# A change to a kernel

A Trainium2 kernel in raw Bass. Each change is traced through the code before it is run; then its result is given, and at the end why.

## The inputs

From the reference program:

~~~python
D_MODEL = 1024
BATCH = 1
SEQ = 512
DEPTH = 2
GRID_W = 64
CTX_LEN = 256
CHUNK = 64
EPS = 1e-6
N_MOD = 6
HY_WIDTH = D_MODEL // 4
HY_ORDER = 2
HY_SHORT = 3
HY_EMB = 33
HY_HIDDEN = 64
HY_FAST_DECAY = 0.3
HY_SLOW_DECAY = 1.5
HY_TARGET = 1e-2
GDN_HEADS = D_MODEL // 256
GDN_DK = 128
GDN_DV = 128
GDN_SHORT = 3
RET_HEADS = D_MODEL // 256
RET_DK = 64
RET_DV = 64
ROPE_BASE = 10000.0
MIX_WIDTH = HY_WIDTH + GDN_HEADS * GDN_DV + RET_HEADS * RET_DV
FFN_HIDDEN = ((8 * D_MODEL + 3 * 256 - 1) // (3 * 256)) * 256
IN_SIZES = (
    3 * HY_WIDTH,
    2 * GDN_HEADS * GDN_DK + GDN_HEADS * GDN_DV,
    GDN_HEADS * GDN_DV,
    2 * GDN_HEADS,
    2 * GDN_HEADS,
    RET_HEADS * RET_DK,
    RET_HEADS * RET_DK,
    RET_HEADS * RET_DV,
    RET_HEADS * RET_DV,
)
IN_WIDTH = sum(IN_SIZES)
kernel_name = 'hybrid_hyena_gdn_retention_dit'
~~~

The reference program's inputs, by name, type and shape:

~~~text
x: float32 [1, 512, 1024]
c: float32 [1, 1024]
ctx: float32 [1, 256, 1024]
c_ctx: float32 [1024]
mod_w: float32 [2, 1024, 6144]
mod_b: float32 [2, 6144]
norm1_g: float32 [2, 1024]
w_in: float32 [2, 1024, 3856]
hy_conv_w: float32 [2, 3, 768]
hy_conv_b: float32 [2, 768]
hy_f_w1: float32 [2, 33, 64]
hy_f_b1: float32 [2, 64]
hy_f_freq1: float32 [2, 64]
hy_f_w2: float32 [2, 64, 64]
hy_f_b2: float32 [2, 64]
hy_f_freq2: float32 [2, 64]
hy_f_w3: float32 [2, 64, 1024]
hy_bias: float32 [2, 2, 256]
gdn_conv_w: float32 [2, 3, 1536]
gdn_a_log: float32 [2, 2, 4]
gdn_dt_bias: float32 [2, 2, 4]
gdn_norm_g: float32 [2, 128]
ret_decay_logit: float32 [2, 2, 4]
w_out: float32 [2, 1024, 1024]
norm2_g: float32 [2, 1024]
ffn_w_in: float32 [2, 1024, 5632]
ffn_w_out: float32 [2, 2816, 1024]
final_norm_g: float32 [1024]
~~~

## The kernel

This version passes the check below. Parts that the changes do not touch are left out, as marked.

~~~python
import math
from contextlib import ExitStack
import numpy as np
import concourse.bass as bass
from concourse import mybir
F32 = mybir.dt.float32
BF16 = mybir.dt.bfloat16
F32R = mybir.dt.float32r
ALU = mybir.AluOpType
ACT = mybir.ActivationFunctionType
P = 128
D = 1024
DC = D // P
CTX = 256
LAT = 512
TOK = CTX + LAT
DEPTH = 2
FF = 2816
FC = FF // P
HYW = 256
HEADS = 4
# ... lines 22 to 24 left out
SEG = {"ctx": (0, CTX), "lat": (CTX, LAT)}
BLK = 2048
RING = 3
HY_COL, QKV_COL, Z_COL, AB_COL = 0, 768, 2304, 2816
RQ_COL, RK_COL, RV_COL, RG_COL = 2832, 3088, 3344, 3600
N_MODB, N_OUTB, N_FIB, N_FOB = 24, 4, FC, 2 * DC
IN_BLOCKS = [HY_COL, HY_COL + 256, HY_COL + 512, RQ_COL, RK_COL, RV_COL, RG_COL] \
    + [QKV_COL + 256 * i for i in range(6)] + [Z_COL, Z_COL + 256]
N_INB = len(IN_BLOCKS)
MODB, N1G, N2G, FNG = 0, 48, 56, 64
HCW, HCB, GCW, GNG = 72, 90, 96, 132
ALOG, DTB, RLOG, EPSC, EPSQ = 136, 144, 152, 160, 161
NPAR = 164
# ... lines 38 to 44 stand in the diff
PI_IN = 3.1415925
WORK = 22528
W_TAB, W_K, W_CONV, W_RAW, W_TOK = 0, 8192, 14336, 17408, 19724
W_RQK, W_RV, W_RC, W_ROPE, W_D, W_DT, W_P = 0, 3072, 4608, 8576, 9600, 12672, 14208
W_RM = 17280
W_QKV, W_G, W_GRAW, W_GSQ = 0, 9216, 9216, 9216 + 3 * 772
# ... lines 51 to 55 left out
    def did(self, key=None):
        self.n += 1
        if key is not None:
            self.values[(self.name, key)] = self.n
        return self.sem, 1
    def at(self, *key):
        return self.sem, self.values.get((self.name, key[0] if len(key) == 1 else key), 1)
def backbone(nc, values, tokens, cond, weights, w_ab, layer_params, filter_params, mats, level_masks,
             tab_lat, tab_ctx, win_lat, win_ctx, zpos, ret_tab, rope_tab, out):
    with ExitStack() as stack:
        def sb(name, shape, dt=F32):
            return stack.enter_context(nc.sbuf_tensor(name, shape, dt))
        def semaphore(name):
            return stack.enter_context(nc.semaphore(name))
        xT = sb("xT", [P, DC, TOK])
        ring = sb("ring", [P, RING, BLK])
        tmp_at = nc.sbuf_base
        tmp = sb("tmp", [P, 4, 512])
        area = nc.sbuf_base
        hT = sb("hT", [P, DC, TOK])
        mix = sb("mix", [P, DC, TOK])
        work = sb("work", [P, WORK])
        def over(name, shape, at):
            return nc.alloc_sbuf_tensor_at(name, shape, F32R, offset=area + 4 * at)
        hid = [over("hid_hi", [P, FC, LAT], DC * 2 * LAT), over("hid_lo", [P, FC, LAT], DC * 2 * LAT + FC * LAT)]
        hmod = [over("hmod_hi", [P, DC, LAT], 0), over("hmod_lo", [P, DC, LAT], DC * LAT)]
# ... lines 82 to 88 stand in the diff
                    nc.alloc_sbuf_tensor_at("in_lo", [P, 2, DC * P], F32R, offset=tmp_at)]
        mat = sb("mat", [P, 8, P])
        lev = sb("lev", [P, 2, P + 64 * (NLEV - 1)], BF16)
        par = sb("par", [P, NPAR])
        wab = sb("wab", [P, DC * 16])
# ... lines 94 to 98 left out
        rstd = sb("rstd", [P, TOK])
        gs = sb("gs", [P, 10, CHUNKS, 8])
        lam = sb("lam", [P, 4, 8])
# ... lines 102 to 107 stand in the diff
            v = work[:, at:at + n]
            if len(shape) == 2:
                return v.rearrange("p (a b) -> p a b", b=shape[1])
            if len(shape) == 3:
                return v.rearrange("p (a b c) -> p a b c", b=shape[1], c=shape[2])
            return v
        ident = mat[:, IDENT, :]
        ones = mat[:, ONES, :]
        eps = par[:, EPSC:EPSC + 1]
        epsq = par[:, EPSQ:EPSQ + 1]
        landed = [semaphore(f"weights_landed_{i}") for i in range(RING)]
# ... lines 119 to 126 left out
        S = {(e, p): Steps(semaphore(f"{e}_{p}_steps"), f"{e}_{p}", values) for e in engines for p in PARTS}
# ... lines 128 to 136 left out
        def stages():
            for l in range(DEPTH):
# ... lines 139 to 151 left out
                yield "out", l
                for seg in (("lat", "ctx") if l == 0 else ("lat",)):
                    yield "norm2_" + seg, l
                    yield "ffn_in_" + seg, l
                    yield "ffn_out_" + seg, l
            yield "final", DEPTH - 1
        ORDER = list(stages())
        def chained(stage):
            return stage.startswith("ffn_in")
        def before(stage):
            i = ORDER.index(stage)
            return ORDER[i - 1] if i else None
        N_LAYER = N_MODB + N_INB + N_OUTB + N_FIB + N_FOB
        OFFSET = {"mod": 0, "in": N_MODB, "out": N_MODB + N_INB, "fi": N_MODB + N_INB + N_OUTB,
                  "fo": N_MODB + N_INB + N_OUTB + N_FIB}
        STREAM, POSITION = [], {}
        for l_ in range(DEPTH):
# ... lines 169 to 172 left out
            for s_ in (("lat", "ctx") if l_ == 0 else ("lat",)):
                for part, count in (("fi", N_FIB), ("fo", N_FOB)):
                    for i in range(count):
                        POSITION[l_, part + "_" + s_, i] = len(STREAM)
                        STREAM.append(N_LAYER * l_ + OFFSET[part] + i)
        def block_no(l, part, i):
            return POSITION[l, part, i]
        PIECES = [(n, m) for l_ in range(DEPTH)
                  for part, first, count in [("mod", 0, N_MODB), ("in", 7, N_INB), ("out", 0, N_OUTB)]
                  + [(p_ + "_" + s_, 0, c_)
                                                          for s_ in (("lat", "ctx") if l_ == 0 else ("lat",))
                                                          for p_, c_ in (("fi", N_FIB), ("fo", N_FOB))]
                  for n in (POSITION[l_, part, i] for i in range(first, count)) for m in range(2)]
        PIECE = {p_: q for q, p_ in enumerate(PIECES)}
        OF_MOD = {POSITION[l_, "mod", i] for l_ in range(DEPTH) for i in range(N_MODB)}
        OF_IN = {POSITION[l_, "in", i] for l_ in range(DEPTH) for i in range(7, N_INB)}
        OF_ROWS = {POSITION[l_, "fo_" + s_, i] for l_ in range(DEPTH)
                   for s_ in (("lat", "ctx") if l_ == 0 else ("lat",)) for i in range(N_FOB)}
        def piece(q):
# ... lines 192 to 198 stand in the diff
                raw = ring[:, n % RING, P * k0:P * k1].rearrange("p (k c) -> p k c", c=P)
            else:
                k0, k1 = 0, DC
                raw = ring[:, n % RING, :].rearrange("p (k c) -> p k c", k=DC)[:, :, P * m:P * m + P]
            parts = [w[:, q % 2, 0:P * (k1 - k0)].rearrange("p (k c) -> p k c", c=P)
                     for w in (in_parts if n in OF_IN else wpart)]
            return n, k0, k1 - k0, raw, parts
        def wait_block(eng, n):
            eng.wait_ge(landed[n % RING], 16 * (n // RING + 1))
        def segs(l, both=False):
            return ["lat", "ctx"] if (l == 0 or both) else ["lat"]
# ... lines 210 to 251 left out
        def units_of(l, c):
            at = sum(len(segs(l, both=(k >= 4))) for k in range(c))
            return list(enumerate(segs(l, both=(c >= 4)), at))
        def squares():
# ... lines 256 to 265 stand in the diff
            return 1 - n if n < 2 else CHUNKS + 1 - n
        def need_o(l, n):
            return l < DEPTH - 1 or n >= 2
        def flat(v):
            return v.rearrange("p h c -> p (h c)")
        def group(d):
# ... lines 272 to 276 left out
            for i, k in enumerate(("S", "Sgl")):
                o = 3072 + (2 * d + i) * 512
                g[k] = hTf[:, o:o + 512].rearrange("p (h c) -> p h c", c=P)
            return g
# ... lines 281 to 288 stand in the diff
            return v.unsqueeze(2).broadcast_to([P, HEADS, P])
        def all_heads(m):
            return m.unsqueeze(1).broadcast_to([P, HEADS, P])
# ... lines 292 to 295 left out
        block = stack.enter_context(nc.Block())
        @block.sync
        def _(sp):
# ... lines 299 to 301 left out
            for n, at in enumerate(STREAM):
                if n == 2 * RING:
                    sp.dma_start(xT[:, :, :], tokens).then_inc(tokens_in, 16)
                if n >= RING:
                    if (n - RING, 1) in PIECE:
                        sp.wait_ge(*S["vector", "proj"].at("lo", PIECE[n - RING, 1]))
                    else:
                        sp.wait_ge(*S["tensor", "proj"].at("block", n - RING))
                sp.dma_start(ring[:, n % RING, :], weights[at, :, :]).then_inc(landed[n % RING], 16)
            sp.wait_ge(*S["vector", "proj"].at("final", 7))
            sp.dma_start(out, hT[:, :, CTX:TOK]).then_inc(stored, 16)
            sp.wait_ge(stored, 16)
        @block.tensor
        def _(pe):
            T = S["tensor", "proj"]
            V = S["vector", "proj"]
            A = S["scalar", "proj"]
            def mod(l):
# ... lines 320 to 329 left out
                for b in range(N_MODB):
# ... lines 331 to 333 left out
                    for m in range(2):
                        q = PIECE[n, m]
                        k0, kc, parts = piece(q)[1], piece(q)[2], piece(q)[4]
# ... lines 337 to 343 left out
                        mm.then_inc(*T.did(("piece", q)))
# ... lines 345 to 352 left out
            def norm(name, l, sgs):
                for s in sgs:
                    t0, w = SEG[s]
                    for k in range(DC):
                        pe.wait_ge(*A.at(name, l, s, "sq", k))
                        sq = norm_area(name, s)[:, k, :]
                        mm = pe.matmul(ps[:, 0 if s == "lat" else 1, 0:w], ones, sq,
                                       start=(k == 0), stop=(k == DC - 1))
                    mm.then_inc(*T.did((name, l, s)))
            def product(name, l, item, m, n, s, src, kc, free, cols=None):
                t0, w = SEG[s]
                bank = item % 3 + (0 if s == "lat" else 3)
                if free is not None:
                    pe.wait_ge(*free)
                wv = ring[:, n % RING, :].rearrange("p (k c) -> p k c", c=256)
                for k in range(kc):
                    mm = pe.matmul(ps[:, bank, 0:w], wv[:, k, P * m:P * m + P], src[:, k, t0:t0 + w],
                                   start=(k == 0), stop=(k == kc - 1))
                mm.then_inc(*T.did((name, l, item, s)))
            def columns(name, l, part, blocks, sgs_of, src, evac, kc=DC, between=None):
                item = 0
                for b in blocks:
                    n = block_no(l, part, b)
                    wait_block(pe, n)
                    for m in range(2):
                        ss = sgs_of(item)
                        for s in ss:
                            free = evac(item - 3, s) if item >= 3 and s in sgs_of(item - 3) else None
                            product(name, l, item, m, n, s, src, kc, free)
                        if m == 1:
                            T.values[(T.name, ("block", n))] = T.n
                        if between is not None:
                            between(item)
                        item += 1
            def hy_proj(l):
                columns("hy", l, "in", range(0, 3), lambda i: segs(l), hT,
                        lambda i, s: A.at("hy", l, i, s))
            def ret_proj(l):
                both = lambda i: segs(l, both=(i in (2, 3)))
# ... lines 392 to 406 left out
                for m in range(2):
                    for s in segs(l):
                        item = 4 + m
                        free = A.at("ret", l, item - 3, s) if s in both(item - 3) else None
# ... lines 411 to 413 left out
                def between(i):
                    if i == 1:
                        gate_sums(l)
                    if 3 <= i < 11:
                        head_norm(l, i - 3)
# ... lines 419 to 432 left out
            def split_product(q, out_, src, k_at, start=True, stop=True, made=None):
                n, k0, kc, raw, parts = piece(q)
                for i, (a, b) in enumerate(((1, 0), (0, 1), (0, 0))):
                    for k in range(kc):
                        if made is not None and i < 2:
                            pe.wait_ge(*made[b](k))
                        mm = pe.matmul(out_, parts[a][:, k, :], src(b, k_at + k), start=(start and i == 0 and k == 0),
                                       stop=(stop and i == 2 and k == kc - 1))
                return mm
            def out_proj(l):
                for item in range(DC):
                    q = PIECE[block_no(l, "out", item // 2), item % 2]
                    pe.wait_ge(*V.at("lo", q))
                    for s in segs(l):
# ... lines 447 to 449 left out
                        split_product(q, ps[:, item % 3 + (0 if s == "lat" else 3), 0:w],
                                      lambda b, k: mixp[b][:, k, t0:t0 + w], 0,
                                      made=(lambda k: A.at("mix_hi", l, k), lambda k: V.at("mix_lo", l, k))
# ... lines 453 to 455 left out
            def ffn_in(l, s):
                w = SEG[s][1]
                for item in range(2 * FC):
                    q = PIECE[block_no(l, "fi_" + s, item // 2), item % 2]
                    pe.wait_ge(*V.at("lo", q))
                    if item >= 6:
                        pe.wait_ge(*(V if item % 2 else A).at("fi", l, s, item - 6))
                    split_product(q, ps[:, item % 6, 0:w], lambda b, k: hmod[b][:, k, 0:w], 0,
                                  made=(lambda k: A.at("h_hi", l, s, k), lambda k: V.at("h_lo", l, s, k))
                                  if item == 0 else None)\
                        .then_inc(*T.did(("fi", l, s, item)))
                    T.values[(T.name, ("piece", q))] = T.n
            def ffn_out(l, s):
                w = SEG[s][1]
                for item in range(DC):
                    for part in range(4):
                        q = PIECE[block_no(l, "fo_" + s, 2 * item + part // 2), part % 2]
                        pe.wait_ge(*V.at("lo", q))
                        if part == 0 and item >= 6:
                            pe.wait_ge(*V.at("fo", l, s, item - 6))
                        split_product(q, ps[:, item % 6, 0:w], lambda b, k: hid[b][:, k, 0:w],
                                      11 * (part // 2) + piece(q)[1], start=(part == 0), stop=(part == 3))\
                            .then_inc(*T.did(("fo", l, s, item, part)))
                        T.values[(T.name, ("piece", q))] = T.n
            TH, VH, AH, GH = (S[e, "hyena"] for e in engines)
            def filters(l, s):
# ... lines 482 to 506 left out
                pe.wait_ge(tables_in, tables_count(("mod" if s == "lat" else "filter_ctx"), l))
# ... lines 508 to 520 stand in the diff
                tab = tables(s)
                conv = wk(W_CONV, 4, TOK)
                tok = wk(W_TOK, 4, 512)
# ... lines 524 to 564 left out
            def retention(l):
                rqk = wk(W_RQK, 4, TOK)
                rv = wk(W_RV, CHUNKS, 256)
                pr = wk(W_P, 6, 512)
                pe.wait_ge(tables_in, tables_count("ret_proj", l))
                for c in range(4):
# ... lines 571 to 580 stand in the diff
                for s, h, chunks in ret_work(l):
                    t0, w = SEG[s]
# ... lines 583 to 603 left out
                for s in segs(l):
# ... lines 605 to 611 left out
                    for p in range(2):
                        oc, cc, sq, rs = ret_out(s, p)
# ... lines 614 to 617 left out
            TG, VG, AG, GG = (S[e, "gdn"] for e in engines)
            def gate_sums(l):
# ... lines 620 to 627 left out
                mm.then_inc(*TG.did((l, "gc")))
            def head_norm(l, c):
                for u, s in units_of(l, c):
# ... lines 631 to 634 left out
                        pe.wait_ge(*AG.at(l, "sqrt", u - 2))
# ... lines 636 to 644 stand in the diff
                G = [group(d) for d in range(2)]
# ... lines 646 to 651 left out
                def decay(n, d):
# ... lines 653 to 657 left out
                    four(bank(d, 0), lambda h: G[d]["Ag"][:, h, :], lambda h: mat[:, GT if d == 0 else LT, :])\
                        .then_inc(*TG.did((l, n, d, "dec")))
                def gram(n, d):
                    cs = slice(P * chunk_of(n, d), P * chunk_of(n, d) + P)
                    pe.wait_ge(*AG.at(l, n, d, "dec"))
                    four(bank(d, 0), lambda h: qkv[:, 4 + h, cs], lambda h: qkv[:, 4 + h, cs])\
                        .then_inc(*TG.did((l, n, d, "G")))
                def scores(n, d):
                    cs = slice(P * chunk_of(n, d), P * chunk_of(n, d) + P)
                    pe.wait_ge(*VG.at(l, n, d, "L"))
                    if need_o(l, n):
                        four(bank(d, 0), lambda h: qkv[:, h, cs], lambda h: qkv[:, 4 + h, cs])\
                            .then_inc(*TG.did((l, n, d, "A")))
# ... lines 671 to 691 left out
                for n in range(CHUNKS + 1):
# ... lines 693 to 745 left out
                    for i in range(1, NLEV):
                        part, ahead = between.get(i, (None, 0))
                        for d in range(2):
# ... lines 749 to 754 left out
                            mm.then_inc(*TG.did((l, n, d, "P", i)))
                        if part and n + ahead < CHUNKS:
                            part(n + ahead, 0)
                        for d in range(2):
# ... lines 759 to 766 left out
                            mm.then_inc(*TG.did((l, n, d, "XP", i)))
                        if part and n + ahead < CHUNKS:
                            part(n + ahead, 1)
# ... lines 770 to 783 stand in the diff
                if stage == "mod":
                    mod(l)
                elif stage == "norm1":
                    norm("norm1", l, ["lat", "ctx"])
# ... lines 788 to 816 left out
        def _(act):
            T, V, A, G = (S[e, "proj"] for e in engines)
            TH, VH, AH, GH = (S[e, "hyena"] for e in engines)
            TR, VR, AR, GR = (S[e, "ret"] for e in engines)
            TG, VG, AG, GG = (S[e, "gdn"] for e in engines)
# ... lines 822 to 878 left out
            def gdn_proj(l):
# ... lines 880 to 888 left out
                for k in range(DC):
                    act.activation(hpart[0][:, k, :], hT[:, k, :], ACT.Copy).then_inc(*A.did(("hT_hi", l, k)))
# ... lines 891 to 914 left out
                        silu(11)
# ... lines 916 to 923 stand in the diff
                    split_hi(q + 1)
            def mix_hi(l, k):
                lo = 0 if l == 0 else CTX
                act.activation(mixp[0][:, k, lo:TOK], mix[:, k, lo:TOK], ACT.Copy).then_inc(*A.did(("mix_hi", l, k)))
            def out_proj(l):
                q0 = PIECE[block_no(l, "out", 0), 0]
                split_hi(q0)
# ... lines 931 to 940 left out
            def ffn_in(l, s):
                w = SEG[s][1]
                q0 = PIECE[block_no(l, "fi_" + s, 0), 0]
                for item in range(2 * FC):
                    next_piece(q0 + item, q0 + 2 * FC - 1)
                    i = item // 2
                    if item % 2 == 0:
                        act.wait_ge(*T.at("fi", l, s, item))
                        if i >= 2:
                            act.wait_ge(*V.at("fi", l, s, item - 3))
                        act.activation(tmp[:, i % 2, 0:w], ps[:, item % 6, 0:w], ACT.Silu)\
                            .then_inc(*A.did(("fi", l, s, item)))
                    else:
                        act.wait_ge(*V.at("fi", l, s, item))
                        act.activation(hid[0][:, i, 0:w], tmp[:, 2 + i % 2, 0:w], ACT.Copy)\
                            .then_inc(*A.did(("hid_hi", l, s, i)))
            def ffn_out(l, s):
                q0 = PIECE[block_no(l, "fo_" + s, 0), 0]
                for q in range(q0, q0 + 2 * N_FOB):
                    split_hi(q)
# ... lines 961 to 972 stand in the diff
                    act.activation(modrow[:, b % 2, :], ps[0:4, b % 2, 0:256], ACT.Copy)\
                        .then_inc(*A.did(("modrow", l, b)))
                    if b in FILTERS_ACT:
# ... lines 976 to 978 left out
            def filters(l, s):
# ... lines 980 to 983 left out
                for i in range(2):
                    act.wait_ge(*VH.at(l, s, "arg", i))
                    act.activation(hb, arg, ACT.Sin).then_inc(*AH.did((l, s, "sin", i)))
                    yield
                K = spectrum()
                for j in range(nt):
# ... lines 990 to 1001 stand in the diff
                for t in range(nt):
# ... lines 1003 to 1009 left out
            def retention(l):
                rc = work[:, W_RC:W_RC + 3968]
                act.wait_ge(tables_in, tables_count("ret_proj", l))
                for h in range(HEADS):
                    dt, tmp = decay_of(h)
# ... lines 1015 to 1074 left out
            def gdn(l):
# ... lines 1076 to 1082 left out
                for n in range(CHUNKS + 1):
# ... lines 1084 to 1095 left out
                    for i in range(NLEV):
# ... lines 1097 to 1103 left out
                            if i == 4 and n + 1 < CHUNKS:
                                moved("dec", n + 1, d, 0, ("dec",), ("dec",), ACT.Exp)
# ... lines 1106 to 1126 stand in the diff
                if stage == "mod":
                    if l == 0:
                        act.wait_ge(start_in, 48)
                        act.activation(condT[:, :, :], condT[:, :, :], ACT.Silu).then_inc(*A.did("silu_c"))
                        act.activation(cond_parts[:, 4 * DC:4 * DC + P], ones, ACT.Copy).then_inc(*A.did())
# ... lines 1132 to 1165 left out
        def _(dve):
            T, V, A, G = (S[e, "proj"] for e in engines)
            TH, VH, AH, GH = (S[e, "hyena"] for e in engines)
            TR, VR, AR, GR = (S[e, "ret"] for e in engines)
            TG, VG, AG, GG = (S[e, "gdn"] for e in engines)
            def step(ins, steps, key=None):
                ins.then_inc(*steps.did(key))
                dve.wait_ge(steps.sem, steps.n)
            def mod(l):
# ... lines 1175 to 1178 left out
                filt = filters(l, "lat")
                for b in range(N_MODB):
# ... lines 1181 to 1187 stand in the diff
                dve.wait_ge(*T.at("turned", l, N_MODB - 1))
# ... lines 1189 to 1233 left out
            def hy_proj(l):
# ... lines 1235 to 1254 left out
                    dve.tensor_copy(rv[:, c, :], ps[:, 6 + c % 2, 0:256]).then_inc(*V.did(("rv", l, c)))
# ... lines 1256 to 1261 stand in the diff
                step(dve.tensor_copy(gs[:, 5, :, :], ab[:, :, 8:16]), VG, (l, "ab"))
# ... lines 1263 to 1281 left out
            def head_scale(l, c):
                for u, s in units_of(l, c):
# ... lines 1284 to 1286 left out
                    dve.reciprocal(rs, rs).then_inc(*VG.did((l, "nrec", u)))
# ... lines 1288 to 1313 left out
            def split_lo(q):
                n, k0, kc, raw, parts = piece(q)
                dve.wait_ge(*A.at("hi", q))
                dve.tensor_tensor(parts[1], raw, parts[0].bitcast(F32), ALU.subtract).then_inc(*V.did(("lo", q)))
            def out_proj(l):
                q0 = PIECE[block_no(l, "out", 0), 0]
                split_lo(q0)
                for k in range(DC):
                    lo = 0 if l == 0 else CTX
# ... lines 1323 to 1332 left out
            def ffn_in(l, s):
                w = SEG[s][1]
                q0 = PIECE[block_no(l, "fi_" + s, 0), 0]
                for item in range(2 * FC):
                    if item < 2 * FC - 1:
                        split_lo(q0 + item + 1)
                    if item % 2:
                        i = item // 2
                        h = tmp[:, 2 + i % 2, 0:w]
                        dve.wait_ge(*T.at("fi", l, s, item))
                        dve.wait_ge(*A.at("fi", l, s, item - 1))
                        step(dve.tensor_tensor(h, ps[:, item % 6, 0:w], tmp[:, i % 2, 0:w], ALU.mult), V,
                             ("fi", l, s, item))
                        dve.wait_ge(*A.at("hid_hi", l, s, i))
                        dve.tensor_tensor(hid[1][:, i, 0:w], h, hid[0][:, i, 0:w].bitcast(F32), ALU.subtract)\
                            .then_inc(*V.did(("hid_lo", l, s, i)))
            def ffn_out(l, s):
                q0 = PIECE[block_no(l, "fo_" + s, 0), 0]
                split_lo(q0)
                for i in range(DC):
                    for part in range(4):
                        if 4 * i + part < 2 * N_FOB - 1:
                            split_lo(q0 + 4 * i + part + 1)
                    dve.wait_ge(*T.at("fo", l, s, i, 3))
                    residual(("fo", l, s, i), i, s, 40, i % 6)
            def filters(l, s):
# ... lines 1359 to 1378 left out
                dve.wait_ge(tables_in, tables_count(("mod" if s == "lat" else "filter_ctx"), l))
# ... lines 1380 to 1483 left out
            def gdn(l):
# ... lines 1485 to 1511 left out
                        dve.tensor_copy(g["S"], bank(d, 3)).then_inc(*VG.did((l, n, d, "S")))
                    else:
                        dve.wait_ge(*GG.at(l, n, d, "Sgl"))
                        dve.tensor_tensor(g["S"], g["Sgl"], bank(d, 3), ALU.add).then_inc(*VG.did((l, n, d, "S")))
# ... lines 1516 to 1529 left out
                for n in range(CHUNKS):
# ... lines 1531 to 1546 left out
                    for i in range(1, NLEV):
                        for d in range(2):
                            g = G_[d]
                            dve.wait_ge(*TG.at(l, n, d, "P", i))
                            mask = lev[:, d, P + 64 * (i - 1):P + 64 * i].rearrange("p (n b) -> p n b", b=1 << i)\
                                .unsqueeze(1).broadcast_to([P, HEADS, 64 >> i, 1 << i])
                            dve.tensor_tensor(packed(g["P"], i), joined(bank(d, 1), d, i), mask, ALU.mult)\
                                .then_inc(*VG.did((l, n, d, "P", i)))
                        for d in range(2):
                            g = G_[d]
                            dve.wait_ge(*TG.at(l, n, d, "XP", i))
# ... lines 1558 to 1566 left out
                                attention(n + 1, d)
                for d in range(2):
# ... lines 1569 to 1584 stand in the diff
                if stage == "mod":
                    mod(l)
                elif stage == "norm1":
                    norm("norm1", l, ["lat", "ctx"])
# ... lines 1589 to 1617 left out
        def _(pool):
            T, V, A, G = (S[e, "proj"] for e in engines)
            TH, VH, AH, GH = (S[e, "hyena"] for e in engines)
            TR, VR, AR, GR = (S[e, "ret"] for e in engines)
            TG, VG, AG, GG = (S[e, "gdn"] for e in engines)
# ... lines 1623 to 1627 left out
            def filters(l, s):
                L = SEG[s][1]
                nt = L // P
                o = 0 if s == "lat" else 1536
# ... lines 1632 to 1639 stand in the diff
                    .then_inc(tables_in, 16)
                hp, hn = halves(s)
# ... lines 1642 to 1782 left out
        lo, hi = math.log(1e-2) / 1.5, math.log(1e-2) / 0.3
        w = np.exp(-t[:, None] * np.abs(np.linspace(lo, hi, HYW))[None, :])
        w = w.reshape(L // P, P, HYW)
        first = w[0:1].copy()
        first[0, 0] = 0
# ... lines 1788 to 1790 left out
    for L, at in ((LAT, 0), (CTX, LAT)):
# ... lines 1792 to 1818 left out
    blocks = []
# ... lines 1820 to 1889 left out
~~~

## The check

Each version is built for the chip and then run in the instruction-level simulator with its race detector on. The run must end, and the outputs must be finite and agree with the reference within bounds. A version can fail by a data race, a semaphore race, a deadlock, NaN or inf, wrong values, a read of memory that it has not written, or a refusal by the build. The simulator fills memory that was never written with NaN and refuses most reads of bytes that still belong to an earlier tile.

## Change 1, to the kernel above

~~~diff
--- before.py
+++ after.py
@@ -38,7 +38,9 @@
 IDENT, ONES, PERM, BD64, LE, GT, GE, LT = range(8)
 FW1, FW2, FW3, FVEC, FBIAS = 0, 64, 128, 1152, 1156
 NFP = FBIAS + 512
-FILTERS_PE, FILTERS_DVE, FILTERS_ACT = (3, 8, 12, 15, 17, 19), (5, 10, 14, 17, 19, 21), (6, 11)
+FILTERS_PE = (1, 4, 7, 8, 9, 10, 13, 15, 17, 19)
+FILTERS_DVE = (2, 5, 8, 9, 10, 11, 12)
+FILTERS_ACT = (3, 6, 14, 16, 18, 20)
 MAGIC = 1.5 * 2.0 ** 23
 TWO_PI_HI = 6.28125
 TWO_PI_LO = 2 * math.pi - 6.28125
@@ -82,7 +84,8 @@
         mixp = [over("mix_hi", [P, DC, TOK], 2 * DC * TOK), over("mix_lo", [P, DC, TOK], 3 * DC * TOK)]
         w_at = DC * 2 * LAT + 2 * FC * LAT
         wpart = [over("w_hi", [P, 2, DC * P], w_at), over("w_lo", [P, 2, DC * P], w_at + 2 * DC * P)]
-        mod_parts = [over("mod_hi", [P, 2, BLK // 2], 1024), over("mod_lo", [P, 2, BLK // 2], 1024 + BLK)]
+        mod_parts = [[over(f"mod_{part}_{i}", [P, BLK // 2], BLK // 2 * at) for i, at in enumerate(places)]
+                     for part, places in (("hi", (1, 2, 3)), ("lo", (4, 5, 11)))]
         part_at = 2 * DC * TOK + W_HPART
         hpart = [over("h_hi", [P, DC, TOK], part_at), over("h_lo", [P, DC, TOK], 0)]
         in_parts = [over("in_hi", [P, 2, DC * P], part_at + DC * TOK),
@@ -102,6 +105,7 @@
         ps = stack.enter_context(nc.psum_tensor("ps", [P, 8, 512], F32))
         mixf = mix[:, :, :].rearrange("p a b -> p (a b)")
         hTf = hT[:, :, :].rearrange("p a b -> p (a b)")
+        ab_rows = tmp[0:16, :, :].rearrange("p a b -> p (a b)")[:, 0:TOK]
         modrow = hTf[0:4, 0:512].rearrange("p (i c) -> p i c", i=2)
         def wk(at, *shape):
             n = int(np.prod(shape))
@@ -192,7 +196,7 @@
             n, m = PIECES[q]
             if n in OF_MOD:
                 cut = [v.rearrange("p (k c) -> p k c", c=256) for v in
-                       [ring[:, n % RING, BLK // 2 * m:BLK // 2 * (m + 1)]] + [w[:, q % 2, :] for w in mod_parts]]
+                       [ring[:, n % RING, BLK // 2 * m:BLK // 2 * (m + 1)]] + [w[q % 3][:, :] for w in mod_parts]]
                 return n, 4 * m, 4, cut[0], cut[1:]
             if n in OF_ROWS:
                 k0, k1 = ((0, 6), (6, 11))[m]
@@ -256,10 +260,13 @@
             return wk(W_GSQ, 2, 512)
         def roots():
             return wk(W_GSQ + 1024, 2, 512)
-        def out_units(l):
-            for h in range(HEADS):
-                for s in segs(l):
-                    yield h, s
+        def head_squares_of():
+            return {"lat": wk(W_G, HEADS, LAT), "ctx": wk(W_G + HEADS * LAT, HEADS, CTX)}
+        def head_roots_of():
+            at = W_G + HEADS * TOK
+            return {"lat": work[:, at:at + LAT], "ctx": work[:, at + LAT:at + TOK]}
+        def norm_place(s, h):
+            return ps[:, 2 + h, 0:LAT] if s == "lat" else ps[:, 6 + h // 2, CTX * (h % 2):CTX * (h % 2) + CTX]
         def chunk_of(n, d):
             if d == 0:
                 return n
@@ -281,8 +288,6 @@
         oacc = hTf[:, 0:4 * TOK].rearrange("p (h t) -> p h t", t=TOK)
         def joined(v, d, i):
             return v.rearrange("p h (n t b) -> p h n t b", t=2, b=1 << i)[:, :, :, d, :]
-        def joined_of(v, d, i):
-            return v.rearrange("p (n t b) -> p n t b", t=2, b=1 << i)[:, :, d, :]
         def packed(v, i):
             return v.rearrange("p (h n b) -> p h n b", h=HEADS, b=1 << i)
         def per_head(v):
@@ -508,13 +513,14 @@
                 pe.wait_ge(*VH.at(l, s, "bias"))
                 pe.wait_ge(*GH.at(l, s, "diff", nt - 1))
                 for j in range(nt):
-                    for i, b in ((0, 6), (1, 0)):
+                    for i, b in ((0, 6), (1, 5)):
                         if j >= 1:
                             pe.wait_ge(*AH.at(l, s, "K", i, j - 1))
                         for t in range(nt):
                             mm = pe.matmul(ps[:, b, :], tab[:, i, t, P * j:P * j + P], sd[:, i, t, :],
                                            start=(t == 0), stop=(t == nt - 1))
                         mm.then_inc(*TH.did((l, s, "K", i, j)))
+                    yield
             def long_conv(l, s):
                 t0, L = SEG[s]
                 nt = L // P
@@ -571,10 +577,14 @@
                     pe.matmul(ps[:, c, :], mat[:, PERM, :], rqk[:, c, CTX:TOK], start=True, stop=True)\
                         .then_inc(*TR.did((l, "perm", c)))
                 pe.wait_ge(params_in, 32 * (l + 1))
+                for b, (t0, w) in zip((6, 7), (SEG["lat"], SEG["ctx"])):
+                    for k in range(DC):
+                        mm = pe.matmul(ps[0:16, b, 0:w], wab[:, 16 * k:16 * k + 16], hT[:, k, t0:t0 + w],
+                                       start=(k == 0), stop=(k == DC - 1))
+                    mm.then_inc(*T.did(("ab_row", l, b)))
+                pe.wait_ge(*V.at("ab_row", l, 7))
                 for c in range(CHUNKS):
-                    for k in range(DC):
-                        mm = pe.matmul(ps[:, 6, 16 * c:16 * c + 16], hT[:, k, P * c:P * c + P],
-                                       wab[:, 16 * k:16 * k + 16], start=(k == 0), stop=(k == DC - 1))
+                    mm = pe.transpose(ps[:, 6, 16 * c:16 * c + 16], ab_rows[:, P * c:P * c + P], ident[0:16, 0:16])
                 mm.then_inc(*T.did(("ab", l)))
                 pe.wait_ge(*VR.at(l, "rope", 3))
                 pe.wait_ge(*S["vector", "gdn"].at(l, "ab"))
@@ -636,9 +646,9 @@
                     pe.wait_ge(*AG.at(l, "nsq", u))
                     pe.matmul(ps[:, 6 + u % 2, 0:w], ones, squares()[:, u % 2, 0:w], start=True, stop=True)\
                         .then_inc(*TG.did((l, "nrm", u)))
-            def four(out_, lhs, rhs, start=True, stop=True, skip=False):
+            def four(out_, lhs, rhs):
                 for h in range(HEADS):
-                    mm = pe.matmul(out_[:, P * h:P * h + P], lhs(h), rhs(h), start=start, stop=stop)
+                    mm = pe.matmul(out_[:, P * h:P * h + P], lhs(h), rhs(h), start=True, stop=True)
                 return mm
             def gdn(l):
                 qkv = wk(W_QKV, 12, TOK)
@@ -770,14 +780,19 @@
                         for d in range(2):
                             x_turned(n, d, i)
             def gdn_out(l):
-                osq = wk(W_G, 2, 512)
-                for u, (h, s) in enumerate(out_units(l)):
+                osq, rs = head_squares_of(), head_roots_of()
+                for s in segs(l):
                     w = SEG[s][1]
-                    if u >= 2:
-                        pe.wait_ge(*AG.at(l, "osqrt", u - 2))
-                    pe.wait_ge(*AG.at(l, "osq", u))
-                    pe.matmul(ps[:, u % 2, 0:w], ones, osq[:, u % 2, 0:w], start=True, stop=True)\
-                        .then_inc(*TG.did((l, "onrm", u)))
+                    for h in range(HEADS):
+                        pe.wait_ge(*AG.at(l, "osq", s, h))
+                        mm = pe.matmul(ps[32 * h:32 * h + 32, 0 if s == "lat" else 1, 0:w], ones[:, 0:32],
+                                       osq[s][:, h, :], start=True, stop=True)
+                    mm.then_inc(*TG.did((l, "onrm", s)))
+                for s in segs(l):
+                    pe.wait_ge(*VG.at(l, "orec", s))
+                    for h in range(HEADS):
+                        pe.matmul(norm_place(s, h), ones[32 * h:32 * h + 1, :], rs[s][32 * h:32 * h + 1, :],
+                                  start=True, stop=True).then_inc(*TG.did((l, "ospread", s, h)))
             for stage, l in ORDER:
                 if before((stage, l)) and not chained(stage):
                     fence(pe, before((stage, l)))
@@ -916,8 +931,9 @@
             def split_hi(q):
                 n, k0, kc, raw, parts = piece(q)
                 wait_block(act, n)
-                if q >= 2:
-                    act.wait_ge(*T.at("piece", q - 2))
+                depth = 3 if n in OF_MOD else 2
+                if q >= depth:
+                    act.wait_ge(*T.at("piece", q - depth))
                 act.activation(parts[0], raw, ACT.Copy).then_inc(*A.did(("hi", q)))
             def next_piece(q, last):
                 if q < last:
@@ -961,12 +977,12 @@
             def mod(l):
                 filt = filters(l, "lat")
                 q0 = PIECE[block_no(l, "mod", 0), 0]
-                split_hi(q0)
-                split_hi(q0 + 1)
+                for q in range(3):
+                    split_hi(q0 + q)
                 for b in range(N_MODB):
-                    if b + 1 < N_MODB:
-                        split_hi(q0 + 2 * b + 2)
-                        split_hi(q0 + 2 * b + 3)
+                    for q in (2 * b + 3, 2 * b + 4):
+                        if q < 2 * N_MODB:
+                            split_hi(q0 + q)
                     act.wait_ge(*T.at("block", block_no(l, "mod", b)))
                     if b >= 2:
                         act.wait_ge(*T.at("turned", l, b - 2))
@@ -990,12 +1006,13 @@
                     kj = K[:, j, :].rearrange("p (n c) -> p n c", n=2)
                     for i in range(2):
                         act.wait_ge(*TH.at(l, s, "K", i, j))
-                        src = ps[:, 0 if i else 6, :].rearrange("p (n c) -> p n c", n=2)
+                        src = ps[:, 5 if i else 6, :].rearrange("p (n c) -> p n c", n=2)
                         if i == 0:
                             act.activation(kj[:, :, 0:256], src, ACT.Copy).then_inc(*AH.did())
                             act.activation(kj[:, :, 512:768], src, ACT.Copy).then_inc(*AH.did((l, s, "K", i, j)))
                         else:
                             act.activation(kj[:, :, 256:512], src, ACT.Copy).then_inc(*AH.did((l, s, "K", i, j)))
+                    yield
             def long_conv(l, s):
                 nt = SEG[s][1] // P
                 tok = wk(W_TOK, 4, 512)
@@ -1106,21 +1123,19 @@
                         for d in range(2):
                             moved("Y", n, d, 3, ("YT", i), ("Y", i))
             def gdn_out(l):
-                osq, rs = wk(W_G, 2, 512), wk(W_G + 1024, 2, 512)
-                units = list(out_units(l))
+                osq, rs = head_squares_of(), head_roots_of()
+                for s in segs(l):
+                    t0, w = SEG[s]
+                    for h in range(HEADS):
+                        act.activation(osq[s][:, h, :], oacc[:, h, t0:t0 + w], ACT.Square)\
+                            .then_inc(*AG.did((l, "osq", s, h)))
+                for s in segs(l):
+                    w = SEG[s][1]
+                    act.wait_ge(*TG.at(l, "onrm", s))
+                    act.activation(rs[s], ps[:, 0 if s == "lat" else 1, 0:w], ACT.Sqrt, bias=eps, scale=1.0 / P)\
+                        .then_inc(*AG.did((l, "osqrt", s)))
                 for k in (0, 1, 6, 7):
                     mix_hi(l, k)
-                for u, (h, s) in enumerate(units):
-                    t0, w = SEG[s]
-                    if u >= 2:
-                        act.wait_ge(*TG.at(l, "onrm", u - 2))
-                    act.activation(osq[:, u % 2, 0:w], oacc[:, h, t0:t0 + w], ACT.Square)\
-                        .then_inc(*AG.did((l, "osq", u)))
-                    act.wait_ge(*TG.at(l, "onrm", u))
-                    if u >= 2:
-                        act.wait_ge(*VG.at(l, "omul", u - 2))
-                    act.activation(rs[:, u % 2, 0:w], ps[:, u % 2, 0:w], ACT.Sqrt, bias=eps, scale=1.0 / P)\
-                        .then_inc(*AG.did((l, "osqrt", u)))
             for stage, l in ORDER:
                 if before((stage, l)) and not chained(stage):
                     fence(act, before((stage, l)))
@@ -1181,7 +1196,7 @@
                     for m in range(2):
                         split_lo(PIECE[block_no(l, "mod", b), m])
                     if b in FILTERS_DVE:
-                        next(filt)
+                        next(filt, None)
                 for _ in filt:
                     pass
                 dve.wait_ge(params_in, 32 * (l + 1))
@@ -1256,6 +1271,9 @@
             def rows(v):
                 return v.unsqueeze(1).broadcast_to([P, CHUNKS, 8])
             def gate_inputs(l):
+                for b, (t0, w) in zip((6, 7), (SEG["lat"], SEG["ctx"])):
+                    dve.wait_ge(*T.at("ab_row", l, b))
+                    dve.tensor_copy(ab_rows[:, t0:t0 + w], ps[0:16, b, 0:w]).then_inc(*V.did(("ab_row", l, b)))
                 ab = ps[:, 6, 0:96].rearrange("p (c x) -> p c x", x=16)
                 dve.wait_ge(*T.at("ab", l))
                 step(dve.tensor_tensor(gs[:, 1, :, :], ab[:, :, 0:8], rows(par[:, DTB:DTB + 8]), ALU.add), VG)
@@ -1569,16 +1587,18 @@
                     state(CHUNKS - 1, d)
                     output(CHUNKS - 1, d)
             def gdn_out(l):
-                rs = wk(W_G + 1024, 2, 512)
-                for u, (h, s) in enumerate(out_units(l)):
+                rs = head_roots_of()
+                for s in segs(l):
+                    dve.wait_ge(*AG.at(l, "osqrt", s))
+                    step(dve.reciprocal(rs[s], rs[s]), VG, (l, "orec", s))
+                for s in segs(l):
                     t0, w = SEG[s]
-                    dve.wait_ge(*AG.at(l, "osqrt", u))
-                    step(dve.reciprocal(rs[:, u % 2, 0:w], rs[:, u % 2, 0:w]), VG)
-                    o = oacc[:, h, t0:t0 + w]
-                    step(dve.scalar_tensor_tensor(o, o, par[:, GNG:GNG + 1], rs[:, u % 2, 0:w], ALU.mult, ALU.mult),
-                         VG, (l, "omul", u))
-                    z = mix[:, 2 + h, t0:t0 + w]
-                    step(dve.tensor_tensor(z, z, o, ALU.mult), VG)
+                    for h in range(HEADS):
+                        dve.wait_ge(*TG.at(l, "ospread", s, h if s == "lat" else h | 1))
+                        o = oacc[:, h, t0:t0 + w]
+                        step(dve.scalar_tensor_tensor(o, o, par[:, GNG:GNG + 1], norm_place(s, h), ALU.mult, ALU.mult), VG)
+                        z = mix[:, 2 + h, t0:t0 + w]
+                        step(dve.tensor_tensor(z, z, o, ALU.mult), VG)
             for stage, l in ORDER:
                 if before((stage, l)) and not chained(stage):
                     fence(dve, before((stage, l)))
@@ -1632,8 +1652,6 @@
                 n0 = 0 if s == "lat" else LAT
                 pool.dma_start(mixf[0:64, o:o + NFP], filter_params[l, :, :]).then_inc(filter_in, 16)
                 pool.dma_start(mixf[0:64, o + NFP:o + NFP + L], zpos[:, n0:n0 + L]).then_inc(filter_in, 16)
-                if s == "lat":
-                    pool.wait_ge(*T.at("block", block_no(l, "mod", 4)))
                 o += NFP + 4 * L
                 pool.dma_start(mixf[:, o:o + 256 * (nt + 1)], win_lat if s == "lat" else win_ctx).then_inc(tables_in, 16)
                 pool.dma_start(work[:, W_TAB:W_TAB + 4 * nt * L], tab_lat if s == "lat" else tab_ctx)\
~~~

### Trace

1. Hunks in order.
- FILTERS_PE/DVE/ACT: new block numbers for the interleaved filter steps.
- `mod_parts`: three hi slots and three lo slots at 1024 × (1,2,3) and (4,5,11) of `area`.
- `ab_rows`: a view of `tmp[0:16]`, 768 columns.
- `piece`: `q % 3` for mod pieces.
- Helpers: head squares at W_G, roots behind them, `norm_place` in banks 2-7. `out_units` and `joined_of` go.
- PE filters: bank 5 in place of 0, and a yield per j.
- PE retention: `ab_row` matmuls in banks 6 and 7, then transposes.
- `four` loses its flags.
- PE `gdn_out`: column-tiled sums, then one-row broadcasts.
- ACT: depth 3, three pieces ahead, bank 5, a yield per j, new `gdn_out`.
- DVE: `next(filt, None)`, the `ab_row` copies, new `gdn_out`.
- Pool: the wait on mod block 4 goes.

2. Mod slots. hT is 0..6144 of `area` and mix is 6144..12288. The hi slots cover 1024..4096 and the lo slots 4096..6144 and 11264..12288. `modrow` is 0..512 and is clear of them. The last lo slot is mixf 5120..6144. The latent filter data in mix starts at 0: NFP = 1668, plus 4·512 = 3716, plus the window 256·5 = 4996. That stays 124 elements below 5120. The place of `cond_parts` and `halves` is in lines left out.

3. Slot reuse. ACT first makes pieces 0, 1, 2 with no wait in layer 0. At b=0 it makes 3 and 4, waiting on pieces 0 and 1, both of block 0. At b=12 it makes 27 and 28, waiting on 24 and 25, both of block 12. At b=22 it makes 47, and 48 is cut by `q < 2 * N_MODB`. Every piece is made once. In layer 1 q0 = 48+16+8+76+76 = 224, so the first three wait on 221..223, finished ffn pieces. DVE's lo write follows `A.at("hi", q)`, which itself followed the PE's release of q-3.

4. Can the ring stall on the longer lead? At b ACT needs block b+2. SP loads it after lo of block b-1, which DVE makes from hi pieces already issued. No cycle.

5. Generator counts. ACT has two sin yields and now nt=4 more: six, with six entries. PE had six entries before the K part, and four yields are added: ten entries. DVE had six plain `next` calls, so it has at least six yields; the seventh call can run the tail, and its default of None covers exhaustion. If the tail did not finish at b=12, PE at b=13 would wait on `bias` for ever. The latent steps fit the pattern PE 1, DVE 2, ACT 3, PE 4, DVE 5, ACT 6, PE 7-10, DVE 8-11 and tail 12, but the DVE yields are left out, so exactly six is an inference.

6. K handshake. PE at 13 makes j=0 and ACT at 14 reads it after block 14. PE at 15 waits on that read. Block 15 needs pieces 30 and 31, made by ACT at b=13 and at the start of b=14, before ACT's K step. No cycle. The last is PE 19, ACT 20. ACT reads bank 0 for `modrow` at even b, so the move away from bank 0 is what the interleave requires. Whether `turned` holds bank 5 is not printed.

7. Pool wait. Its removal lets the tables reach work 0..8192 sooner. In layer 1 that region held `hid`. The `zpos` load just above the removed wait also lands on `hid` bytes with no wait of its own printed, so both depend on the stage fence, which is not shown. The same DMAs raise `tables_in` in the same order.

8. Gate rows. PE writes `ps[0:16, 6, 0:512]` and bank 7 for 256 columns; lhsT is [128,16] and rhs [128,w], which agree. DVE copies each after its `T.at("ab_row", l, b)`. PE waits `V.at("ab_row", l, 7)`, whose count follows the bank 6 copy, then transposes [16,128] with a [16,16] identity into `16c:16c+16` of bank 6. All 768 columns of `ab_rows` have been written by then. Result layout is unchanged: token on partition, 16 values per chunk.
Is `tmp` live? It is shared with `in_lo`, which belongs to the later gdn projection. The name `tmp` in ACT's retention is a local from `decay_of`. The waits are acyclic: the perm matmuls precede, so DVE rope work can finish before these copies.

9. `gdn_out` memory. Squares take 9216..12288 of work and roots 12288..13056. `mix_hi` is work 0..6144, `mix_lo` 6144..12288. ACT's early `mix_hi` for k=0,1,6,7 touches 0..1536 and 4608..6144. `mix_lo` is not written in the printed DVE `gdn_out`, so the squares are safe until the next stage.

10. Sums. Head h writes partitions 32h..32h+32 of bank 0 or 1 with lhsT [128,32]. The Trainium skill's PSUM page makes the zero region bank × quadrant and lets column tiles share a bank, so four starts do not harm each other. Matmuls complete in program order, hence one increment on the last covers four. ACT reads all 128 partitions, all written. DVE inverts them, and PE waits `orec`.

11. Broadcasts. lhsT `ones[32h:32h+1, :]` and rhs row 32h start on the same row tile, and output is 128 partitions. Latent heads use banks 2,3,4,5. DVE reads bank 2 while PE may write 3: apart. Context heads 0 and 1 both go to bank 6, columns 0..256 and 256..512, and 2 and 3 to bank 7. DVE waits `h | 1`, so it never reads bank 6 during head 1's write. Start of head 1 clears bits, not data, so head 0's values stand.

12. Do heads 0 and 1 collide with each other? They are row tiles 0 and 32, all quadrants, one bank, with no wait between. The skill's PSUM page says two row tiles of one tiling mode in one bank × quadrant raise a collision on silicon. That is a genuine chip hazard in layer 0. Whether the simulator's detector treats two instructions of one in-order engine as unordered is not settled by the printed text; the columns are disjoint, so a check by bytes sees nothing.

13. DVE's multiply takes o from SBUF and one PSUM input, which is legal. The factor 1·x summed over one row is the same reciprocal, so values hold. ACT and PE run both segments' loops in the same order as DVE, without a circular wait.

14. Removed names. `joined_of` and the flags of `four` have no printed use left; the printed calls pass three arguments. Uses in lines left out cannot be excluded.

15. Weighing. Slots, counts and handshakes close. The riskiest new access is the pair of context broadcasts in bank 6; against DVE it is closed by `h if s == "lat" else h | 1`, and between the two matmuls only PE's queue order stands. The forecast is a pass, with a bank conflict as the leading alternative.

Verdict before the run: it passes the check (chance of passing: 69 in 100).

### Result

The version failed with a data race.

~~~text
PsumBankConflict: PSUM bank conflict (core 0): PE WRITE(ps) and the earlier PE WRITE(ps) both use PSUM bank 6, partitions 0-31, and nothing orders them: the earlier instruction is PE instruction #3365 and engine PE is only synchronized with PE instructions through #3360. PSUM collision: two Tensor Engine matmuls from different row tiles (stationary operands at SBUF partitions 0 and 32, tiling mode 32x128) write the same PSUM bank quadrant (partitions 0-127 and 0-127) without ordering. The PE array runs different row tiles of one tiling mode concurrently; on trn2 this is NRT error 1004 (PSUM_COLLISION) at 4 or more fp32 columns per matmul and silently wrong sums at 1-2 columns.
Prior Instruction I-4823 :  PE Matmult wait:S[vector_gdn_steps]>=293 out=[dt.float32@ps_set+3072:[[4096, 128], [1, 256]]] in=[dt.float32@work_set+12800:[[22528, 1], [1, 256]], dt.float32@mat_set+128:[[1024, 1], [1, 128]]] start_tensor_calc=True stop_tensor_calc=True tile_size=(32, 128) tile_position=(0, 0)  update:S[tensor_gdn_steps]++1
Current Instruction I-4824 :  PE Matmult out=[dt.float32@ps_set+3328:[[4096, 128], [1, 256]]] in=[dt.float32@work_set+733696:[[22528, 1], [1, 256]], dt.float32@mat_set+32896:[[1024, 1], [1, 128]]] start_tensor_calc=True stop_tensor_calc=True tile_size=(32, 128) tile_position=(32, 0)  update:S[tensor_gdn_steps]++1
~~~

## Trying a fix

Step 12 found this. PE #3365 (I-4823, row tile 0, `ps` 3072) and I-4824 (row tile 32, `ps` 3328) are context heads 0 and 1 in bank 6. Heads 2 and 3 repeat it in bank 7. Each odd context head needs a wait on its predecessor's completion.

~~~diff
--- before.py
+++ after.py
@@ -792,4 +792,6 @@
                     pe.wait_ge(*VG.at(l, "orec", s))
                     for h in range(HEADS):
+                        if s == "ctx" and h % 2:
+                            pe.wait_ge(*TG.at(l, "ospread", s, h - 1))
                         pe.matmul(norm_place(s, h), ones[32 * h:32 * h + 1, :], rs[s][32 * h:32 * h + 1, :],
                                   start=True, stop=True).then_inc(*TG.did((l, "ospread", s, h)))
~~~

Heads 1 and 3 now start only after the write of head 0 or 2 has completed, in both shared banks. The awaited increment belongs to a matmul already issued, so no cycle arises, and no count changes. DVE still waits for `h | 1`. Latent heads keep four separate banks. The remaining risk is a later fault, in `out` or layer 1, that this stop hid; it weighs little against the closed ordering. Chance of passing: 87 in 100.

The patched version passed the check.

The pass confirms that the two added waits satisfy the check; it was not run on a chip. They cure the fault: an odd context head starts only after the write before it in its bank has completed. "Each odd context head needs a wait" is too strict: a bank of its own, chosen in `norm_place`, would also serve. Bank 7's wait was not tested alone.

## Why change 1 failed

The rule is in the message and in the PSUM page of the Trainium skill: matmuls from different row tiles of one tiling mode must not write one bank × quadrant without ordering, and disjoint columns do not help. Before the change, `gdn_out` multiplied by the full `ones`, so no two of its matmuls sat in different row tiles.

A chip would be harmed: the PSUM page measured error 1004 at 4 or more fp32 columns per matmul, and these matmuls write 256.

The trace in hindsight. Step 12 reached the exact pair and the exact rule, then left it open: "Whether the simulator's detector treats two instructions of one in-order engine as unordered is not settled", and noted that "a check by bytes sees nothing". The check text itself names a race detector. The TensorE page says that row tiles run concurrently, about 4 ns apart, while their matmuls still start and end in program order. Queue order is therefore no separation. The PSUM page leaves it to software to synchronize them.

Step 15 then let "only PE's queue order stands" count towards a pass, against the page cited three steps earlier. Step 11's "so head 0's values stand" is the other false conclusion: it holds only if head 0's write has completed before head 1's matmul starts, and nothing ordered the two. What step 11 says of `h | 1` is true, but that wait orders DVE only and says nothing about PE against PE. The patched version keeps it and adds the missing wait on PE.

Step 10 holds: its four matmuls differ in column tile, not row tile.

To carry over. When a change puts matmul operands in different row tiles, here by cutting them to one row at partitions 32h, list the row tile, the tiling mode, the PSUM bank and the quadrants of each matmul; two different row tiles of one tiling mode in one bank × quadrant need a wait or an explicit drain between them, or separate banks or quadrants, or one row tile for both, even with disjoint columns on one queue.
